# A change to a kernel

A Trainium2 kernel in Tile. Each change is traced through the code before it is run; then its result is given, and at the end why.

## The inputs

From the reference program:

~~~python
D_MODEL = 1024
BATCH = 1
SEQ = 512
DEPTH = 1
N_MIXERS = 2
N_META = 16
N_HEADS = 16
HEAD_DIM = D_MODEL // N_HEADS
N_IDX_HEADS = 8
IDX_DIM = 64
TOPK_MAX = 256
Q_BLOCK = 128
REL_BUCKETS = 32
REL_MAX_DIST = 128
CONV_WIDTH = 31
D_FF = -(-8 * D_MODEL // (3 * 256)) * 256
LN_EPS = 1e-5
DEEPNORM_ALPHA = (2 * DEPTH) ** 0.25
DEEPNORM_BETA = (8 * DEPTH) ** -0.25
N_ATTN_LAYERS = (DEPTH + N_MIXERS - 1) // N_MIXERS
N_CONV_LAYERS = DEPTH // N_MIXERS
ATTN_W = N_HEADS * HEAD_DIM
SPLITS = [ATTN_W, 2 * ATTN_W, 3 * ATTN_W,
          3 * ATTN_W + N_IDX_HEADS * IDX_DIM,
          3 * ATTN_W + N_IDX_HEADS * IDX_DIM + IDX_DIM]
IN_W = SPLITS[-1] + N_IDX_HEADS
kernel_name = "hybrid_dsa_conformer_deepnorm"
_drawn_inputs = setup_inputs
def setup_inputs(seed: int = 0) -> dict:
    key = jax.random.key(seed)
    ks = jax.random.split(key, 24)
    nrm = lambda k, shape, s: jax.random.normal(k, shape, jnp.float32) * s
    D = D_MODEL
    col_scale = jnp.ones((IN_W,), jnp.float32).at[2 * ATTN_W:3 * ATTN_W].set(DEEPNORM_BETA)
    return {
        "x": nrm(ks[0], (BATCH, SEQ, D), 1.0),
        "meta_tokens": nrm(ks[1], (N_META, D), 1.0),
        "rel_bias": nrm(ks[2], (REL_BUCKETS, N_HEADS), 0.5),
        "w_in_attn": nrm(ks[3], (N_ATTN_LAYERS, D, IN_W), D ** -0.5) * col_scale,
        "w_o_attn": nrm(ks[4], (N_ATTN_LAYERS, ATTN_W, D), ATTN_W ** -0.5 * DEEPNORM_BETA),
        "w_pw1": nrm(ks[5], (N_CONV_LAYERS, D, 2 * D), D ** -0.5),
        "b_pw1": nrm(ks[6], (N_CONV_LAYERS, 2 * D), 0.02),
        "w_dw": nrm(ks[7], (N_CONV_LAYERS, CONV_WIDTH, D), CONV_WIDTH ** -0.5),
        "b_dw": nrm(ks[8], (N_CONV_LAYERS, D), 0.02),
        "conv_ln_g": 1.0 + nrm(ks[9], (N_CONV_LAYERS, D), 0.02),
        "conv_ln_b": nrm(ks[10], (N_CONV_LAYERS, D), 0.02),
        "w_pw2": nrm(ks[11], (N_CONV_LAYERS, D, D), D ** -0.5 * DEEPNORM_BETA),
        "b_pw2": nrm(ks[12], (N_CONV_LAYERS, D), 0.02),
        "ln1_g": 1.0 + nrm(ks[13], (DEPTH, D), 0.02),
        "ln1_b": nrm(ks[14], (DEPTH, D), 0.02),
        "ffn_w_gate": nrm(ks[15], (DEPTH, D, D_FF), D ** -0.5),
        "ffn_w_up": nrm(ks[16], (DEPTH, D, D_FF), D ** -0.5),
        "ffn_w_down": nrm(ks[17], (DEPTH, D_FF, D), D_FF ** -0.5 * DEEPNORM_BETA),
        "ln2_g": 1.0 + nrm(ks[18], (DEPTH, D), 0.02),
        "ln2_b": nrm(ks[19], (DEPTH, D), 0.02),
    }
def setup_inputs(seed=0):
    import zlib
    import numpy as np
    out = dict(_drawn_inputs(seed))
    spreads = {}
    factors = {'rel_bias': 2.711, 'ln1_b': 2.746, 'ln2_g': 2.907, 'ln2_b': 2.842}
    for name, (base, spread) in spreads.items():
        noise = np.random.default_rng([zlib.crc32(name.encode()), seed]).standard_normal(out[name].shape)
        drawn = base * np.exp(spread * noise) if base else spread * noise
        out[name] = __import__('jax').numpy.asarray(drawn.astype(out[name].dtype))
    for name, factor in factors.items():
        out[name] = (out[name] * factor).astype(out[name].dtype)
    return out
~~~

## The kernel

This version passes the check below. Parts that the changes do not touch are left out, as marked.

~~~python
import math
from contextlib import ExitStack
import numpy as np
import concourse.bass as bass
import concourse.tile as tile
from concourse import mybir
from concourse._compat import with_exitstack
from concourse.masks import make_identity
F32 = mybir.dt.float32
F32R = mybir.dt.float32r
AF = mybir.ActivationFunctionType
ALU = mybir.AluOpType
PSUM = bass.MemoryType.PSUM
P = 128
D = 1024
T = 528
NM = 16
S = 512
NB = 4
KT = D // P
H = 16
HD = 64
NI = 8
DFF = 2816
NF = DFF // P
TOPK = 128
LN_EPS = 1e-5
ALPHA = 2.0 ** 0.25
IDX_SCALE = 8 ** -0.5 * 64 ** -0.5
BIG = 1e30
NONCAUSAL = -3.0e38
TAKEN = -3.3e38
W = [144 + 128 * b for b in range(NB)]
UNIT = 528
TAGS = {"mm": ("mm", 2), "S": ("S", 3), "pt": ("pt", 2), "av": ("av", 1)}
UNITS = {"u": 28, "kq": 14}
LGW, LGN = 1600, 2
LG_AT = {0: 0, 3: 272, 1: 800, 2: 1072}
META = (0, 3, 1, 2)
CHUNKS = (3,3,3)
NQ = 8
AHEAD = 2
BY_POOL = 3
SHARE = 640
WARM = 8
PIECES = 2
BESIDE = (0,0,1,1,1,1,1,1)
SKEW = 0
TOP_V, TOP_M, TOP_P = (4.8,1.0,0.6)
FILL0 = (5.3,4.0)
FILL = (2.3,2.0,1.3)
LATER = (2.4,1.4)
FEW = 4
SHARE1 = 128
SHARE2 = (256,256,0,256)
LATE = 3
LEAD, EARLY = 5, 4
TAIL = 4
REGIONS = [(1, 0, 0, 0, 272), (3, 0, 272, 0, 240), (0, 1, 0, 0, 144), (3, 1, 144, 240, 288), (2, 2, 0, 0, 400)]
BANK_W = [512, 432, 400]
class Logits:
    def __init__(self, x):
        self.x = x
    def at(self, b, lo, hi):
        return self.x[:, LG_AT[b] + lo : LG_AT[b] + hi]
    def blk(self, b):
        return self.at(b, 0, W[b])
    def meta(self):
        rows = self.x.rearrange("p (r c) -> p r c", r=2)[:, :, :544]
        return rows.rearrange("p r (s c) -> p r s c", s=2)[:, :, :, :NM]
class Rows:
    PLACE = {0: (0, 0), 1: (0, 144), 2: (1, 0), 3: (2, 0)}
    WIDTH = [416, 400, 528]
    def __init__(self, unit, name, tag="u"):
        self.t = [unit(f"{name}{i}", tag=tag) for i in range(3)]
    def at(self, b, lo, hi):
        i, off = self.PLACE[b]
        return self.t[i][:, off + lo : off + hi]
    def blk(self, b):
        return self.at(b, 0, W[b])
@with_exitstack
def trunk(ctx, tc, a, out):
    nc = tc.nc
    const = ctx.enter_context(tc.tile_pool(name="const", bufs=1))
    wp = ctx.enter_context(tc.tile_pool(name="wp", bufs=1))
    qp = ctx.enter_context(tc.tile_pool(name="qp", bufs=1))
    up = ctx.enter_context(tc.tile_pool(name="up", bufs=1))
    sm = ctx.enter_context(tc.tile_pool(name="sm", bufs=1))
    ps = ctx.enter_context(tc.tile_pool(name="ps", bufs=1, space=PSUM))
    dp = ctx.enter_context(tc.tile_pool(name="dp", bufs=1, space=bass.MemoryType.DRAM))
    def unit(name, dt=F32, tag="u"):
        return up.tile([P, UNIT], dt, name=name, tag=tag, bufs=UNITS[tag])
    def wide(name, dt=F32):
        return up.tile([P, LGW], dt, name=name, tag="lg", bufs=LGN)
    thirds = []
    def third(name, dt=F32):
        if not thirds or thirds[-1][1] == 3 or thirds[-1][2] != dt:
            thirds.append([wide(name, dt), 0, dt])
        x, i, _ = thirds[-1]
        thirds[-1][1] += 1
        return x[:, i * UNIT : (i + 1) * UNIT]
    def quad(name, n, dt=F32R):
        return qp.tile([P, 4 * UNIT], dt, name=name, tag="q", bufs=NQ)[:, : 4 * n].rearrange("p (j n) -> p j n", j=4)
    def bank(name, tag):
        tag, n = TAGS[tag]
        return ps.tile([P, 512], F32, name=name, tag=tag, bufs=n)
    def small(name, n, bufs=4, dt=F32):
        return sm.tile([P, n], dt, name=name, tag=f"sm{n}", bufs=bufs)
    def act_copy(o, i, scale=1.0):
        nc.scalar.activation(o, i, AF.Copy, scale=scale)
    def sub(eng, o, x, y):
        eng.tensor_tensor(out=o, in0=x, in1=y.bitcast(F32), op=ALU.subtract)
    def raw(name):
        return wp.tile([P, 1056], F32, name=name, tag="wraw", bufs=CHUNKS[0])
    def parted(hi, lo, x, eng):
        act_copy(hi, x)
        sub(eng, lo, x, hi)
    ENG = {"v": nc.vector, "p": nc.gpsimd}
# ... lines 119 to 126 left out
    loaded, split, owed = {}, {}, []
    def load(group, i):
        if i < len(group):
            nm, src, n, _ = group[i]
            if nm not in loaded:
                loaded[nm] = raw(f"r_{nm}")[:, :n]
                nc.sync.dma_start(loaded[nm], src)
    def cut(group, i, late=False):
        if i < len(group):
            nm, _, n, eng = group[i]
            if nm not in split:
                load(group, i)
                hi = wp.tile([P, 1024], F32R, name=f"h_{nm}", tag="whi", bufs=CHUNKS[1])[:, :n]
                lo = wp.tile([P, 1024], F32R, name=f"l_{nm}", tag="wlo", bufs=CHUNKS[2])[:, :n]
                act_copy(hi, loaded[nm])
                split[nm] = (hi, lo)
                if late:
                    for e, c0, c1 in ((nc.vector, 0, SHARE), (nc.gpsimd, SHARE, n)):
                        owed.append((e, lo[:, c0:c1], loaded[nm][:, c0:c1], hi[:, c0:c1]))
                else:
                    sub(ENG[eng], lo, loaded[nm], hi)
    def settle(*engs):
        for x in [x for x in owed if not engs or x[0] in engs]:
            sub(*x)
            owed.remove(x)
    def chunk(name):
        group, i = where[name]
        if name not in split:
            cut(group, i)
        settle()
        return split[name]
    def ahead(name, late=False):
        group, i = where[name]
        cut(group, i + 1, late)
        for j in range(2, AHEAD + 2):
            load(group, i + j)
    def rows_load(name, src, tag="u"):
        x = [unit(f"{name}r{k}", tag=tag)[:, :512] for k in range(KT)]
        for k in range(KT):
            nc.sync.dma_start(x[k], src[k])
        return x
    def rows_cut(name, x, k, eng):
        hi, lo = (unit(f"{name}{c}{k}", F32R)[:, :512] for c in "hl")
        parted(hi, lo, x[k], eng)
        return hi, lo
    ctx.enter_context(tc.manual_schedule())
    g_in, g_qk, g_ff = groups
    pieces = {}
    def piece_load(i, z):
        nm, src, n, _ = g_in[i]
        if z == 0:
            pieces[i] = raw(f"r_{nm}")[:, :n]
        n //= PIECES
        nc.sync.dma_start(pieces[i][:, z * n : z * n + n], src[:, z * n : z * n + n])
    def piece_cut(i, z):
        nm, _, n, _ = g_in[i]
        if z == 0:
            split[nm] = [wp.tile([P, 1024], F32R, name=f"{c}_{nm}", tag=f"w{t}", bufs=CHUNKS[j])[:, :n]
                         for j, c, t in ((1, "h", "hi"), (2, "l", "lo"))]
            loaded[nm] = pieces[i]
        n //= PIECES
        parted(*(x[:, z * n : z * n + n] for x in (*split[nm], pieces[i])), nc.vector)
# ... lines 189 to 198 left out
    ident = const.tile([P, P], F32, name="ident")
    make_identity(nc, ident)
    half_neg = const.tile([P, 1], F32, name="half_neg")
    nc.gpsimd.memset(half_neg, -0.5)
    hm = const.tile([P, KT, 48], F32R, name="hm")
    nc.gpsimd.memset(hm.bitcast(F32), 0.0)
    diag = const.tile([P, NB], F32, name="diag")
    nc.gpsimd.memset(diag, 0.0)
    for g, b in enumerate(META):
        nc.gpsimd.memset(diag[32 * g : 32 * g + 32, b : b + 1], 1.0)
    def mm3(o, terms):
        for i, (lh, ll, rh, rl) in enumerate(terms):
            nc.tensor.matmul(o, lh, rh, start=i == 0, stop=False)
            nc.tensor.matmul(o, lh, rl, start=False, stop=False)
            nc.tensor.matmul(o, ll, rh, start=False, stop=i == KT - 1)
            yield
    def run(steps):
        for _ in steps:
            pass
    def keys(pk, t0, t1, *heads):
        rows = [pk[64 * j : 64 * j + 64, : t1 - t0] for j in range(2)]
        for x, ka in zip(rows, heads):
            act_copy(ka[0:64, t0:t1], x)
        for x, ka in zip(rows, heads):
            sub(nc.vector, ka[64:128, t0:t1], x, ka[0:64, t0:t1])
    def swapped(ka, name):
        kb = unit(name, F32R, "kq")
        nc.sync.dma_start(kb[0:64, :].bitcast(F32), ka[64:128, :].bitcast(F32))
        nc.sync.dma_start(kb[64:128, :].bitcast(F32), ka[0:64, :].bitcast(F32))
        return kb
    def scores(q2, ka, kb, name):
        banks = [bank(f"{name}S{i}", "S") for i in range(3)]
        for b, i, c, k0, n in REGIONS:
            o = banks[i][:, c : c + n]
            nc.tensor.matmul(o, q2[:, b * P : (b + 1) * P], ka[:, k0 : k0 + n], start=True, stop=False)
            nc.tensor.matmul(o, q2[:, b * P : (b + 1) * P], kb[:, k0 : k0 + n], start=False, stop=True)
        return banks
    HALF = ((0, 264), (264, 528))
    def queries(pq, scale, names):
        rows = [pq[64 * j : 64 * j + 64, :] for j in range(2)]
        q2 = [unit(name, F32R, "kq") for name in names]
# ... lines 240 to 249 left out
    def project(name, n0, n1, o):
        wh, wl = chunk(name)
        return mm3(
            o, [(wh[:, k * P : (k + 1) * P], wl[:, k * P : (k + 1) * P], hTh[k][:, n0:n1], hTl[k][:, n0:n1]) for k in range(KT)]
        )
    def index_queries(i):
        pq = bank(f"p_qi{i}", "mm")
        yield from project(f"wqi{i}", NM, T, pq)
        qi[2 * i : 2 * i + 2] = queries(pq, 1.0, [f"qi{2 * i + j}" for j in range(2)])
    qi = []
    first = index_queries(0)
# ... lines 261 to 264 left out
    wh, wl = (x.rearrange("p (k n) -> p k n", k=KT) for x in split["wkw"])
# ... lines 266 to 299 left out
    def bias_rows():
# ... lines 301 to 303 left out
        rdram = dp.tile([H, 384], F32, name="rdram")
        nc.sync.dma_start(rdram, rsb[:H, :384])
        rbig = dp.tile([H, P, 384], F32, name="rbig")
# ... lines 307 to 322 left out
    def repeat(r):
        for x in again:
            nc.sync.dma_start(x[r : 2 * r].bitcast(F32), x[0:r].bitcast(F32))
        if r == 64:
            again.clear()
# ... lines 328 to 351 left out
    def between():
        for i in range(1, 4):
            yield from index_queries(i)
        for t in range(2):
            yield from value_block(0, t, wv)
    fill = between()
    for h in range(NI):
# ... lines 359 to 361 left out
        if h == 0:
# ... lines 363 to 367 left out
            wi = const.tile([P, NB * NI], F32, name="wi")
# ... lines 369 to 384 left out
    def causal(rows, b, fill):
        d = rows.at(b, NM + P * b, NM + P * (b + 1))
        nc.gpsimd.affine_select(d, d, [[-1, P]], ALU.is_ge, fill, base=0, channel_multiplier=1)
# ... lines 388 to 390 left out
    def masked(b):
        if b:
            nc.vector.tensor_scalar(score.blk(b), score.blk(b), -3.2e38, BIG, op0=ALU.is_gt, op1=ALU.mult)
            nc.vector.tensor_copy(bm.at(b, 0, W[b] - 256), mask.at(b, 0, W[b] - 256))
        else:
            nc.vector.tensor_scalar(score.blk(0), least[:, ::-1], -3.2e38, BIG, op0=ALU.is_lt, op1=ALU.mult)
            causal(mask, 0, BIG)
# ... lines 398 to 402 left out
        first = [0] + [SKEW * (b - 1) for b in range(1, NB)]
# ... lines 404 to 419 left out
    def top(us):
        budget[0] += 960 * us
        while budget[0] > 0:
            cost = next(steps, None)
            if cost is None:
                return
            budget[0] -= cost
# ... lines 427 to 468 left out
        due = 0.0
# ... lines 470 to 477 left out
    def bias_load(h):
        if h < H:
            tzs[h] = sm.tile([P, 256], F32, name=f"tz{h}", tag="tz", bufs=2)
            nc.sync.dma_start(
                tzs[h], bass.AP(tensor=rbig.tensor, offset=rbig.offset + h * P * 384 + 127, ap=[[383, P], [1, 256]])
            )
    def stream(late=True):
        group, i = g_qk, where[using[0]][1]
        n = sum(c[0] in split for c in group)
        if n < min(i + 3, where["wo3"][1]):
            cut(group, n, late)
            n += 1
        load(group, n)
        load(group, n + 1)
# ... lines 492 to 506 left out
    att = [None] * 8
    def bias(h, order=(1, 0, 3, 2)):
        if h < H:
            for b in order:
                n = min(W[b], 256)
                nc.gpsimd.tensor_tensor(
                    out=bm.at(b, W[b] - n, W[b]), in0=mask.at(b, W[b] - n, W[b]), in1=tzs[h][:, 256 - n :], op=ALU.add
                )
    def logits(h, banks, order):
        lg, mn = Logits(wide(f"lg{h}")), small(f"mn{h}", 5)
        for i in order:
# ... lines 518 to 524 left out
    def exps(lg, mn, den, n):
        b, i = ((1, 0), (0, 2), (3, 3), (2, 4))[n]
        nc.scalar.activation(
            lg.blk(b), lg.blk(b), AF.Exp, bias=mn[:, i : i + 1], scale=-1.0, accum_out=den[:, b : b + 1]
        )
    def normalise(h, lg, den, blocks=range(NB)):
        b0, b1 = min(blocks), max(blocks) + 1
        rec = small(f"rec{h}", 4)
        nc.vector.reciprocal(rec[:, b0:b1], den[:, b0:b1])
        for b in blocks:
            nc.gpsimd.tensor_tensor(
                out=lg.blk(b), in0=lg.blk(b), in1=rec[:, b : b + 1].to_broadcast([P, W[b]]), op=ALU.mult
            )
    PLAN = [
# ... lines 539 to 542 left out
    parts, metas = {}, {}
    def meta_parts(h, lg):
        x = metas[h] = sm.tile([P, P], F32R, name=f"mh{h}", tag="mh", bufs=1)
        xv = x.rearrange("p (r s t j) -> p r s t j", r=2, s=2, t=2)
        act_copy(xv[:, :, :, 0, :], lg.meta())
        nc.vector.tensor_tensor(
            out=xv[:, :, :, 1, :], in0=lg.meta(), in1=xv[:, :, :, 0, :].bitcast(F32), op=ALU.subtract
        )
    def turn(h, lg, n):
        pieces, cols = PLAN[n]
        pt = bank(f"pt{h}_{n}", "pt")
# ... lines 554 to 557 left out
        return pt
    def part(h, n, pt):
        pieces, cols = PLAN[n]
        hi = unit(f"pt{h}_{n}", F32R)
        lo = hi[:, 256:] if cols == 256 else unit(f"ptl{h}_{n}", F32R)
        act_copy(hi[:, :cols], pt[:, :cols])
        sub(nc.vector, lo[:, :cols], pt[:, :cols], hi[:, :cols])
        parts[h, n] = (hi[:, :cols], lo[:, :cols])
# ... lines 566 to 606 left out
    def projections():
        for p in range(2, 8):
            yield from pair(p)
        paired.append(True)
        yield from first_outputs()
    po = {}
    def out_terms(hf, k, b):
        bs = slice(b * P, (b + 1) * P)
        if hf == 0:
            wh, wl = (x[:, (k % 2) * 512 : (k % 2) * 512 + 512] for x in chunk(f"wo{k // 2}"))
        else:
            wh, wl = wo1[k]
        for i, (l, r) in enumerate(((ath[k], wh), (ath[k], wl), (atl[k], wh))):
            nc.tensor.matmul(po[hf, b], l[:, bs], r, start=k == 0 and i == 0, stop=k == KT - 1 and i == 2)
    def halved(most=8):
        n = KT if paired else FEW
        for _ in range(most):
            if len(ath) < min(n, ready[0] // 2):
                halves()
    def second_half(c):
# ... lines 627 to 629 left out
        hi = woq[-1][:, 2 * (c % 2) : 2 * (c % 2) + 2]
        act_copy(hi.rearrange("p j n -> p (j n)"), x)
        for j in range(2):
            k = 2 * c + j
            lo = (third(f"wol{k}", F32R) if 2 <= k < 5 else unit(f"wol{k}", F32R, "kq" if k < 2 else "u"))[:, :512]
            sub((nc.gpsimd, nc.vector)[c % 2], lo, x[:, 512 * j : 512 * j + 512], hi[:, j])
            wo1.append((hi[:, j], lo))
        load(g_qk, where[f"wr{c}"][1] + 2)
    def first_outputs():
        for b in range(2):
            po[0, b] = bank(f"po0{b}", "mm")
        for k in range(6):
            if k % 2 == 0:
                using[0] = f"wo{k // 2}"
            while len(ath) <= k:
                yield None
            for b in range(2):
                out_terms(0, k, b)
                yield 0.65
        while not free:
            yield None
        for b in (2, 3):
            po[0, b] = bank(f"po0{b}", "S")
        po[1, 0] = bank("po10", "S")
        for k in range(6):
            for b in (2, 3):
                out_terms(0, k, b)
                yield 0.65
            if k == 1:
                cut(g_qk, where["wo3"][1], True)
                load(g_qk, where["wr1"][1])
            if k > 1:
                second_half(k - 2)
        for k in range(6):
            out_terms(1, k, 0)
            yield 0.65
            if k == 0:
                gates.append(gate_load(0))
        for k in (6, 7):
            while len(ath) <= k:
                yield None
            for b in range(NB):
                out_terms(0, k, b)
                yield 0.65
                if k == 7:
                    residual(0, b)
    gates = []
    def gate_load(f):
        if f % 2:
            q = quad(f"gu{f}", 512, F32)
            x, y = (q[:, 2 * i : 2 * i + 2].rearrange("p j n -> p (j n)") for i in range(2))
        else:
            x, y = (raw(f"r_{c}{f}")[:, :1024] for c in ("wx", "wy"))
        nc.sync.dma_start(x, a["wx"][f])
        nc.sync.dma_start(y, a["wy"][f])
        return x, y
    paired, free, wo1, woq = [], [], [], []
    y, gb1 = [], {}
    def broadcast(names, tiles):
        for n in names:
            for hf in range(2):
                t = tiles[n, hf] = unit(f"{n}_{hf}", tag="kq")[:, :512]
                nc.sync.dma_start(t, a[n][:, hf * 512 : hf * 512 + 512].to_broadcast([P, 512]))
    def x_load():
        for b in range(NB):
            y.append([unit(f"y{b}{hf}", tag="kq")[:, :512] for hf in range(2)])
            for hf in range(2):
                nc.sync.dma_start(y[b][hf], a["x"][b * P : (b + 1) * P, hf * 512 : hf * 512 + 512])
    stats = [small(f"st{b}", 12) for b in range(NB)]
    def residual(hf, b):
        nc.vector.scalar_tensor_tensor(y[b][hf], y[b][hf], ALPHA, po[hf, b], op0=ALU.mult, op1=ALU.add)
        nc.vector.bn_stats(stats[b][:, 6 * hf : 6 * hf + 6], y[b][hf])
    rest = projections()
    due = [0.0]
    def fill(us):
        due[0] += us
        while due[0] > 0:
            cost = next(rest, None)
            if cost is None:
                return
            due[0] -= cost
    bias(0, (0, 1, 2, 3))
    last = None
    for h in range(H + 1):
        while h < H and h not in KB:
            fill(0.1)
        if h < H:
# ... lines 717 to 719 left out
        if h:
            t0, t1 = turn(h - 1, last, 0), turn(h - 1, last, 1)
        if h < H:
            now = logits(h, banks, range(5) if h else (2, 0, 4, 1, 3))
# ... lines 724 to 745 left out
        if h == 0:
            normalise(h, now[0], now[2])
            bias(1)
            stream()
            fill(FILL0[1])
            stream()
        else:
            fill((LATER if paired else FILL)[0])
        if h:
            t2 = turn(h - 1, last, 2)
        if 0 < h < H:
            normalise(h, now[0], now[2], (2, 3))
        settle()
        if h:
            part(h - 1, 2, t2)
            halved(2)
        fill((LATER if paired else FILL)[1])
        if h:
            values(h - 1)
            ready[0] = h
        stream()
        if h < H:
            last = now[0]
        if h == H - 2:
            x_load()
    settle()
    halved()
    fill(1000)
    def finish_norm(b, mv, name, gb, g, o, n):
        r, m = small(f"{name}r{b}", 1, bufs=6), small(f"{name}m{b}", 1, bufs=6)
        nc.vector.tensor_scalar(r, mv[:, 1:2], LN_EPS, None, op0=ALU.add)
        nc.gpsimd.tensor_tensor(out=r, in0=r, in1=half_neg, op=ALU.pow)
        nc.gpsimd.tensor_scalar(m, mv[:, 0:1], r, -1.0, op0=ALU.mult, op1=ALU.mult)
        z = y[b][1][:, n:]
        nc.scalar.activation(z, z, AF.Identity, scale=r, bias=m)
        nc.gpsimd.tensor_tensor(out=z, in0=z, in1=gb[g, 1][:, n:], op=ALU.mult)
        nc.gpsimd.tensor_tensor(out=z, in0=z, in1=gb[o, 1][:, n:], op=ALU.add)
        for q, n in ((0, 512), (1, n)):
            if not n:
                continue
            z = y[b][q][:, :n]
            nc.vector.scalar_tensor_tensor(z, z, mv[:, 0:1], gb[g, q][:, :n], op0=ALU.subtract, op1=ALU.mult)
            nc.vector.scalar_tensor_tensor(z, z, r, gb[o, q][:, :n], op0=ALU.mult, op1=ALU.add)
    quarter = {}
    HT = S // 2
    def halves_of(x):
        return x.rearrange("p (i n) -> p i n", i=2)
    def norm(b):
        mv = small(f"mv{b}", 2)
        nc.vector.bn_aggr(mv, stats[b])
        finish_norm(b, mv, "n", gb1, "g1", "b1", SHARE1)
    def turn_norm(b):
        for q in range(2):
            pt = bank(f"tz{b}{q}", "pt")
            for i in range(4):
                nc.tensor.transpose(pt[:, i * P : (i + 1) * P], y[b][q][:, i * P : (i + 1) * P], ident)
            if b % 2 == 0:
                quarter[b // 2, q] = [unit(f"q{b // 2}{q}{i}")[:, :512] for i in range(2)]
            for i in range(2):
                act_copy(
                    halves_of(quarter[b // 2, q][i])[:, :, b % 2 * P : b % 2 * P + P],
                    pt[:, i * 256 : i * 256 + 256].rearrange("p (i n) -> p i n", i=2),
                )
    left = {}
    def left_part(i, x):
        q = quad(f"s{i}", 512)
        hi, lo = (q[:, 2 * j : 2 * j + 2] for j in range(2))
        for j in range(2):
            act_copy(hi[:, j], x[j])
            sub(nc.vector, lo[:, j], x[j], hi[:, j])
        left[i] = [z.rearrange("p j (i n) -> p (j i) n", i=2) for z in (hi, lo)]
    def combine(eng, o, x, y, op):
        for j in range(2):
            eng.tensor_tensor(out=o[j], in0=x[j], in1=y[j], op=op)
    sums = {}
    def left_sum(i):
        if i == 5:
            sums[1] = [unit(f"S1{j}")[:, :512] for j in range(2)]
            combine(nc.vector, sums[1], quarter[1, 0], quarter[1, 1], ALU.add)
            left_part(5, sums[1])
        elif i == 6:
            sums[2] = [unit(f"S2{j}")[:, :512] for j in range(2)]
            combine(nc.gpsimd, sums[2], sums[1], quarter[0, 0], ALU.subtract)
            left_part(6, sums[2])
        elif i == 7:
            combine(nc.gpsimd, quarter[1, 0], quarter[0, 0], quarter[1, 0], ALU.subtract)
            left_part(7, quarter[1, 0])
        else:
            combine(nc.gpsimd, quarter[0, 1], quarter[0, 1], sums[2], ALU.subtract)
            left_part(3, quarter[0, 1])
    right, tsum = {}, {}
    def right_sum(f, i):
        if (f, i) in tsum:
            return
        x, y2 = gates[f]
        b11, b12, b21, b22 = x[:, :512], x[:, 512:], y2[:, :512], y2[:, 512:]
        if f not in tsum:
            tsum[f] = wide(f"T{f}")
        o = b21 if i == 4 else tsum[f][:, 512 * i - 512 : 512 * i]
        if i in (2, 4):
            right_sum(f, i // 2)
        u, v = {1: (b12, b11), 2: (b22, tsum[f][:, :512]), 3: (b22, b12), 4: (b21, tsum[f][:, 512:1024])}[i]
        nc.gpsimd.tensor_tensor(out=o, in0=u, in1=v, op=ALU.subtract)
        tsum[f, i] = o
    T_OF = {5: 1, 6: 2, 7: 3, 4: 4}
    def right_part(f, i):
        if i in T_OF:
            right_sum(f, T_OF[i])
            x = tsum[f, T_OF[i]]
        else:
            x = {1: gates[f][0][:, :512], 2: gates[f][1][:, :512], 3: gates[f][1][:, 512:]}[i]
        n = len(right)
        t = wp.tile([P, 1024], F32R, name=f"w{f}_{i}", tag=("whi", "wlo")[n % 2], bufs=CHUNKS[1 + n % 2])
        hi, lo = right[f, i] = (t[:, :512], t[:, 512:])
        act_copy(hi, x)
        sub(nc.vector, lo, x, hi)
        if i == 3 and f + 2 < NF:
            gates.append(gate_load(f + 2))
    pf = {}
    def product(f, i):
        where_to = {1: "a", 2: "a", 6: "b", 7: "b", 5: "d", 3: "d", 4: "e"}[i]
        first = i in (1, 6, 5, 4)
        if first:
            tag = {"a": "mm", "b": "S", "d": ("S", "av")[f % 2], "e": "pt"}[where_to]
            pf[f, where_to] = bank(f"p{where_to}{f}", tag)[:, :HT]
        o = pf[f, where_to]
        (wh, wl), (sh, sl) = right[f, i], left[i]
        for k in range(4):
            ks = slice(k * P, (k + 1) * P)
            for j, (l, r) in enumerate(((wh, sh), (wh, sl), (wl, sh))):
                nc.tensor.matmul(
                    o, l[:, ks], r[:, k], start=first and k + j == 0, stop=k == 3 and j == 2,
                    skip_group_check=not first,
                )
    hid, ev = [], {}
    def after(f, i):
        add = lambda o, x, y: nc.vector.tensor_tensor(out=o, in0=x, in1=y, op=ALU.add)
        lo, hi = slice(0, HT), slice(HT, S)
        if i == 1:
            ev[f, "m"] = unit(f"m{f}", tag="kq")
            act_copy(ev[f, "m"][:, lo], pf[f, "a"])
        elif i == 2:
            ev[f, "g"] = unit(f"sg{f}")
            nc.scalar.activation(ev[f, "g"][:, lo], pf[f, "a"], AF.Silu)
        elif i == 6:
            add(ev[f, "m"][:, hi], pf[f, "b"], ev[f, "m"][:, lo])
        elif i == 7:
            ev[f, "v"], ev[f, "u"] = unit(f"v{f}", tag="kq"), unit(f"uu{f}")
            add(ev[f, "v"][:, lo], pf[f, "b"], ev[f, "m"][:, lo])
            add(ev[f, "u"][:, hi], pf[f, "d"], ev[f, "v"][:, lo])
        elif i == 3:
            add(ev[f, "u"][:, lo], pf[f, "d"], ev[f, "m"][:, hi])
            hid.append(unit(f"hid{f}")[:, :S])
            nc.gpsimd.tensor_tensor(out=hid[f], in0=ev[f, "g"][:, :S], in1=ev[f, "u"][:, :S], op=ALU.mult)
        seen.add((f, i))
        if i in (4, 7) and {(f, 4), (f, 7)} <= seen:
            add(ev[f, "g"][:, hi], pf[f, "e"], ev[f, "v"][:, lo])
            nc.scalar.activation(ev[f, "g"][:, hi], ev[f, "g"][:, hi], AF.Silu)
    seen = set()
    order = [(0, 1), (1, 1), (0, 2), (1, 2)] + [(f, i) for i in (4, 5, 6, 7) for f in range(2)]
    order += [(0, 3), (2, 1), (1, 3)]
    for f in range(2, NF):
        order += [(f, 6), (f, 5), (f, 2), (f, 7), (f, 4)] + [(f + 1, 1)] * (f + 1 < NF) + [(f, 3)]
    prepared = [0]
    def prepare(n):
        for f, i in order[prepared[0] : n]:
            right_part(f, i)
        for f, i in order[n : n + EARLY]:
            if i in T_OF and f < len(gates) and (i != 4 or (f, 2) in right):
                right_sum(f, T_OF[i])
        prepared[0] = max(prepared[0], n)
    for b in range(NB):
        if b:
            po[1, b] = bank(f"po1{b}", "mm")
        for k in range(0 if b else 6, KT):
            out_terms(1, k, b)
            if b > 1 and k == LATE:
                turn_norm(b - 2)
        residual(1, b)
        norm(b)
        if b == 0:
            gates.append(gate_load(1))
        if b == 1:
            prepare(2)
    left_part(1, quarter[0, 0])
    left_part(2, quarter[0, 1])
    prepare(4)
    for n, (f, i) in enumerate(order):
        if n == 2:
            turn_norm(2)
        if n == 4:
            turn_norm(3)
            left_part(4, quarter[1, 1])
            left_sum(5)
            left_sum(6)
            left_sum(7)
            left_sum(3)
        prepare(min(n + LEAD, len(order)))
        product(f, i)
        if n:
            after(*order[n - 1])
    after(*order[-1])
    gb2 = {}
    broadcast(("g2", "b2"), gb2)
    parts2, pq4 = {}, []
    def hidden_parts(n):
        while len(parts2) < min(n, 2 * NF):
            i = len(parts2)
            if i % 4 == 0:
                pq4.append(quad(f"hp{i}", 512))
            x = pq4[-1][:, i % 4]
            z = hid[i % NF][:, i // NF * HT : i // NF * HT + HT]
            parts2[i // NF, i % NF] = (x[:, :HT], x[:, HT:])
            parted(x[:, :HT], x[:, HT:], z, nc.vector)
    last, kept = [], []
    def keep(f):
        i = (f - 1) // 4
        if f % 4 == 1 and i < TAIL:
            kept.append(raw(f"r_last{i}")[:, :1024])
            nc.sync.dma_start(kept[i], a["wd"][NF - TAIL + i])
        if f % 4 == 3 and i < TAIL:
            if i % 2 == 0:
                last.append((quad(f"wdh{i}", 512), quad(f"wdl{i}", 512)))
                last.append(last[-1])
            hi, lo = last[i] = tuple(
                x[:, 2 * (i % 2) : 2 * (i % 2) + 2].rearrange("p j n -> p (j n)") for x in last[i]
            )
            parted(hi, lo, kept[i], nc.vector)
    for th in range(2):
        outs = [(b, c, c + 512) for b in (2 * th, 2 * th + 1) for c in (0, 512)]
        tags = ("pt", "pt", "av", "S")
        if th:
            outs[3:] = [(3, 512, 768), (3, 768, 1024)]
            tags = ("mm", "mm", "S", "S", "S")
        pd = {o: bank(f"pd{o[0]}{o[1]}", t)[:, : o[2] - o[1]] for o, t in zip(outs, tags)}
        steps = [(f, o) for f in range(NF - TAIL) for o in outs] + [(f, o) for o in outs for f in range(NF - TAIL, NF)]
        done = {}
        for f, o in steps:
            b, c0, c1 = o
            if f < NF - TAIL:
                wh, wl = chunk(f"wd{th}_{f}")
                if o == outs[0]:
                    ahead(f"wd{th}_{f}")
                    if th == 0:
                        keep(f)
            else:
                wh, wl = last[f - NF + TAIL]
                if th == 0 and o == outs[0] and f < NF - 1:
                    i = where["wd1_0"][1] + f - NF + TAIL
                    cut(g_ff, i)
                    load(g_ff, i + 2)
            if o == outs[0]:
                hidden_parts(th * NF + f + 4)
            bs = slice(b % 2 * P, (b % 2 + 1) * P)
            xh, xl = parts2[th, f]
            for i, (l, r) in enumerate(((xh, wh), (xh, wl), (xl, wh))):
                nc.tensor.matmul(
                    pd[o], l[:, bs], r[:, c0:c1], start=f == 0 and i == 0, stop=f == NF - 1 and i == 2
                )
            if f < NF - 1:
                continue
            if b not in done:
                done[b] = (small(f"su{b}", 18, bufs=2), [])
            su, n = done[b]
            z = y[b][c0 // 512][:, c0 % 512 : c0 % 512 + c1 - c0]
            nc.vector.scalar_tensor_tensor(z, z, ALPHA, pd[o], op0=ALU.mult, op1=ALU.add)
            nc.vector.bn_stats(su[:, 6 * len(n) : 6 * len(n) + 6], z)
            n.append(z)
            if c1 < D:
                continue
            mv = small(f"mw{b}", 2)
            nc.vector.bn_aggr(mv, su[:, : 6 * len(n)])
            finish_norm(b, mv, "f", gb2, "g2", "b2", SHARE2[b])
            for q, lo, hi, eng in ((0, 0, 512, nc.sync), (1, 0, SHARE2[b], nc.scalar), (1, SHARE2[b], 512, nc.sync)):
                if lo < hi:
                    eng.dma_start(out[b * P : (b + 1) * P, q * 512 + lo : q * 512 + hi], y[b][q][:, lo:hi])
def _by_column(w, n):
    k = w.shape[0] // P
    return np.ascontiguousarray(w.reshape(k, P, n, P).transpose(2, 1, 0, 3).reshape(n, P, k * P))
def _by_row(w):
    return np.ascontiguousarray(w.reshape(KT, P, 2, 512).transpose(2, 0, 1, 3))
def _onehot():
    m = np.zeros((32, 384), np.float32)
    for i in range(384):
        d = max(255 - i, 0)
        b = d if d < 16 else min(16 + int(math.log(d / 16) / math.log(128 / 16) * 16), 31)
        m[31, i] += 1.0
        m[b, i] -= 1.0
    return m
def kernel(**inputs):
    import concourse.bacc as bacc
    from concourse.bass_utils import run_bass_kernel_spmd
    v = {k: np.asarray(inputs[k]) for k in inputs}
    w = v["w_in_attn"][0]
    h = np.concatenate([v["meta_tokens"], v["x"][0]], axis=0)
    gu = [_by_column(v[f"ffn_w_{c}"][0], NF) for c in ("gate", "up")]
    arrays = {
        "hT": h.T.reshape(KT, P, T),
# ... lines 1044 to 1049 left out
        "wq": _by_column(w[:, 0:1024], 8),
        "wk": _by_column(w[:, 1024:2048], 8),
        "wo4": _by_row(v["w_o_attn"][0]).reshape(2, 4, 2, P, 512).transpose(0, 1, 3, 2, 4).reshape(2, 4, P, 1024),
        "wx": np.concatenate([x[:, :, :512] for x in gu], axis=2),
        "wy": np.concatenate([x[:, :, 512:] for x in gu], axis=2),
        "wd": v["ffn_w_down"][0].reshape(NF, P, D),
        "g1": v["ln1_g"],
        "b1": v["ln1_b"],
        "g2": v["ln2_g"],
        "b2": v["ln2_b"],
    }
    nc = bacc.Bacc("TRN2", target_bir_lowering=False, num_devices=1)
    feed, aps = {}, {}
    for name, x in arrays.items():
        x = np.ascontiguousarray(x)
        feed[f"in_{name}"] = x
        aps[name] = nc.dram_tensor(f"in_{name}", x.shape, mybir.dt.from_np(x.dtype), kind="ExternalInput").ap()
    out = nc.dram_tensor("out", (S, D), F32, kind="ExternalOutput").ap()
    with tile.TileContext(nc, schedule_with_timeline_sim=True) as tc:
        trunk(tc, aps, out)
    r = run_bass_kernel_spmd(nc, [feed], core_ids=[0])
    return r.results[0]["out"].reshape(1, S, D)
~~~

## The check

Each version is built for the chip and then run in the instruction-level simulator with its race detector on. The run must end, and the outputs must be finite and agree with the reference within bounds. A version can fail by a data race, a semaphore race, a deadlock, NaN or inf, wrong values, a read of memory that it has not written, or a refusal by the build. The simulator fills memory that was never written with NaN and refuses most reads of bytes that still belong to an earlier tile. Tile gives a tile its slot at its first write; tiles of one tag take their slots in the order in which the code first writes them, while other ready work may be reordered; a deadlock over slots is found when the kernel is built. The race detector takes semaphore waits and drains, with what follows from them, as order. Queue order serves between TensorE's matmuls and transposes, except in the row-tile case below; on another engine it does not order a compute instruction's write after an earlier compute instruction's read, whatever the distance. It also counts as data races, when nothing orders them, two engines on one PSUM bank and 32-partition quadrant, reads included; two matmuls from different row tiles of one tiling mode into one bank and quadrant; and two Pool instructions in which different Q7 cores both read or both write the same 16 partitions, the cores being counted from each operand's start partition. A wait on an engine's compute instruction covers its earlier compute instructions. Most reads of SBUF or PSUM bytes last written under another tensor's name are refused, padding included.

## Change 1, to the kernel above

~~~diff
--- before.py
+++ after.py
@@ -54,7 +54,8 @@
 SHARE1 = 128
 SHARE2 = (256,256,0,256)
 LATE = 3
-LEAD, EARLY = 5, 4
+LEAD = 4
+LOAD_X, SUM_A, LOAD_Y, SUM_B, SUM_C = 20, 14, 10, 9, 4
 TAIL = 4
 REGIONS = [(1, 0, 0, 0, 272), (3, 0, 272, 0, 240), (0, 1, 0, 0, 144), (3, 1, 144, 240, 288), (2, 2, 0, 0, 400)]
 BANK_W = [512, 432, 400]
@@ -664,7 +665,8 @@
             out_terms(1, k, 0)
             yield 0.65
             if k == 0:
-                gates.append(gate_load(0))
+                load_x(0)
+                load_y(0)
         for k in (6, 7):
             while len(ath) <= k:
                 yield None
@@ -673,16 +675,20 @@
                 yield 0.65
                 if k == 7:
                     residual(0, b)
-    gates = []
-    def gate_load(f):
-        if f % 2:
-            q = quad(f"gu{f}", 512, F32)
-            x, y = (q[:, 2 * i : 2 * i + 2].rearrange("p j n -> p (j n)") for i in range(2))
+    upper, lower = {}, {}
+    def load_x(f):
+        upper[f] = raw(f"r_x{f}")[:, :1024]
+        nc.sync.dma_start(upper[f], a["wgu"][f][:, :1024])
+    def load_y(f):
+        if f < 2:
+            lower[f] = raw(f"r_y{f}")[:, :1024]
         else:
-            x, y = (raw(f"r_{c}{f}")[:, :1024] for c in ("wx", "wy"))
-        nc.sync.dma_start(x, a["wx"][f])
-        nc.sync.dma_start(y, a["wy"][f])
-        return x, y
+            if 2 not in lower:
+                lower[2] = quad("ry", 512, F32).rearrange("p j n -> p (j n)")
+                lower[3] = lower[2][:, 1024:]
+                lower[2] = lower[2][:, :1024]
+            lower[f] = lower[2 + f % 2]
+        nc.sync.dma_start(lower[f], a["wgu"][f][:, 1024:])
     paired, free, wo1, woq = [], [], [], []
     y, gb1 = [], {}
     def broadcast(names, tiles):
@@ -771,23 +777,36 @@
     settle()
     halved()
     fill(1000)
-    def finish_norm(b, mv, name, gb, g, o, n):
+    def finish_norm(b, mv, name, gb, g, o, n, end=False):
         r, m = small(f"{name}r{b}", 1, bufs=6), small(f"{name}m{b}", 1, bufs=6)
         nc.vector.tensor_scalar(r, mv[:, 1:2], LN_EPS, None, op0=ALU.add)
         nc.gpsimd.tensor_tensor(out=r, in0=r, in1=half_neg, op=ALU.pow)
-        nc.gpsimd.tensor_scalar(m, mv[:, 0:1], r, -1.0, op0=ALU.mult, op1=ALU.mult)
         z = y[b][1][:, n:]
-        nc.scalar.activation(z, z, AF.Identity, scale=r, bias=m)
-        nc.gpsimd.tensor_tensor(out=z, in0=z, in1=gb[g, 1][:, n:], op=ALU.mult)
-        nc.gpsimd.tensor_tensor(out=z, in0=z, in1=gb[o, 1][:, n:], op=ALU.add)
-        for q, n in ((0, 512), (1, n)):
-            if not n:
-                continue
-            z = y[b][q][:, :n]
-            nc.vector.scalar_tensor_tensor(z, z, mv[:, 0:1], gb[g, q][:, :n], op0=ALU.subtract, op1=ALU.mult)
-            nc.vector.scalar_tensor_tensor(z, z, r, gb[o, q][:, :n], op0=ALU.mult, op1=ALU.add)
+        if end:
+            nc.vector.tensor_scalar(m, mv[:, 0:1], -1.0, None, op0=ALU.mult)
+            nc.scalar.activation(z, z, AF.Identity, bias=m)
+            nc.gpsimd.tensor_tensor(out=z, in0=z, in1=gb[g, 1][:, n:], op=ALU.mult)
+        parts = [x for x in ((0, y[b][0]), (1, y[b][1][:, :n])) if n or not x[0]]
+        for q, x in parts:
+            w = x.shape[-1]
+            nc.vector.scalar_tensor_tensor(x, x, mv[:, 0:1], gb[g, q][:, :w], op0=ALU.subtract, op1=ALU.mult)
+        if not end:
+            nc.vector.tensor_scalar(m, mv[:, 0:1], r, -1.0, op0=ALU.mult, op1=ALU.mult)
+            nc.scalar.activation(z, z, AF.Identity, scale=r, bias=m)
+            nc.gpsimd.tensor_tensor(out=z, in0=z, in1=gb[g, 1][:, n:], op=ALU.mult)
+            nc.gpsimd.tensor_tensor(out=z, in0=z, in1=gb[o, 1][:, n:], op=ALU.add)
+        for q, x in parts:
+            w = x.shape[-1]
+            nc.vector.scalar_tensor_tensor(x, x, r, gb[o, q][:, :w], op0=ALU.mult, op1=ALU.add)
+        if end:
+            nc.vector.scalar_tensor_tensor(z, z, r, gb[o, 1][:, n:], op0=ALU.mult, op1=ALU.add)
     quarter = {}
     HT = S // 2
+    NAME = {(0, 0): 1, (0, 1): 2, (1, 0): 0, (1, 1): 4}
+    left = {}
+    def left_quad(i):
+        q = quad(f"s{i}", 512)
+        return [q[:, 2 * j : 2 * j + 2].rearrange("p j (i n) -> p (j i) n", i=2) for j in range(2)]
     def halves_of(x):
         return x.rearrange("p (i n) -> p i n", i=2)
     def norm(b):
@@ -795,25 +814,26 @@
         nc.vector.bn_aggr(mv, stats[b])
         finish_norm(b, mv, "n", gb1, "g1", "b1", SHARE1)
     def turn_norm(b):
+        half, at = b // 2, slice(b % 2 * P, b % 2 * P + P)
         for q in range(2):
             pt = bank(f"tz{b}{q}", "pt")
             for i in range(4):
                 nc.tensor.transpose(pt[:, i * P : (i + 1) * P], y[b][q][:, i * P : (i + 1) * P], ident)
             if b % 2 == 0:
-                quarter[b // 2, q] = [unit(f"q{b // 2}{q}{i}")[:, :512] for i in range(2)]
+                quarter[half, q] = [unit(f"q{half}{q}{i}")[:, :512] for i in range(2)]
+                left[NAME[half, q]] = left_quad(NAME[half, q])
+            ptv = pt.rearrange("p (i n) -> p i n", i=4)
+            hi, lo = (x[:, :, at] for x in left[NAME[half, q]])
+            act_copy(hi, ptv)
+            sub(nc.vector, lo, ptv, hi)
             for i in range(2):
-                act_copy(
-                    halves_of(quarter[b // 2, q][i])[:, :, b % 2 * P : b % 2 * P + P],
-                    pt[:, i * 256 : i * 256 + 256].rearrange("p (i n) -> p i n", i=2),
-                )
-    left = {}
+                act_copy(halves_of(quarter[half, q][i])[:, :, at], ptv[:, 2 * i : 2 * i + 2])
     def left_part(i, x):
-        q = quad(f"s{i}", 512)
-        hi, lo = (q[:, 2 * j : 2 * j + 2] for j in range(2))
+        left[i] = left_quad(i)
+        hi, lo = (z.rearrange("p (j i) n -> p j i n", i=2) for z in left[i])
         for j in range(2):
-            act_copy(hi[:, j], x[j])
-            sub(nc.vector, lo[:, j], x[j], hi[:, j])
-        left[i] = [z.rearrange("p j (i n) -> p (j i) n", i=2) for z in (hi, lo)]
+            act_copy(hi[:, j], halves_of(x[j]))
+            sub(nc.vector, lo[:, j], halves_of(x[j]), hi[:, j])
     def combine(eng, o, x, y, op):
         for j in range(2):
             eng.tensor_tensor(out=o[j], in0=x[j], in1=y[j], op=op)
@@ -826,62 +846,95 @@
         elif i == 6:
             sums[2] = [unit(f"S2{j}")[:, :512] for j in range(2)]
             combine(nc.gpsimd, sums[2], sums[1], quarter[0, 0], ALU.subtract)
+            combine(nc.gpsimd, quarter[1, 0], quarter[0, 0], quarter[1, 0], ALU.subtract)
             left_part(6, sums[2])
         elif i == 7:
-            combine(nc.gpsimd, quarter[1, 0], quarter[0, 0], quarter[1, 0], ALU.subtract)
             left_part(7, quarter[1, 0])
         else:
-            combine(nc.gpsimd, quarter[0, 1], quarter[0, 1], sums[2], ALU.subtract)
+            combine(nc.vector, quarter[0, 1], quarter[0, 1], sums[2], ALU.subtract)
             left_part(3, quarter[0, 1])
+    whole = [(0, q, half) for half in range(2) for q in ("11", "21", "12", "22")]
+    order = whole[:4] + [(1, 1)] + whole[4:]
+    order += [(1, 2), (2, 1)] + [(1, i) for i in (5, 6, 7, 4, 3)]
+    for f in range(2, NF):
+        order += [(f, i) for i in (5, 6, 2, 7)] + [(f + 1, 1)] * (f + 1 < NF) + [(f, 4), (f, 3)]
+    base = [order.index((f, 5)) if f else 0 for f in range(NF)]
     right, tsum = {}, {}
-    def right_sum(f, i):
-        if (f, i) in tsum:
+    def plus(o, f, c0, c1):
+        nc.gpsimd.dma_start(o, a["wgu"][f][:, c0:c1], accum_op=ALU.add)
+    def sums_a(f):
+        t = wide(f"T{f}")
+        act_copy(t[:, :1024], upper[f], scale=-1.0)
+        plus(t[:, :1024], f, 512, 1536)
+        tsum[f, 5], tsum[f, 7], tsum[f, 6] = t[:, :512], t[:, 512:1024], t[:, 1024:1536]
+    def sums_b(f):
+        act_copy(tsum[f, 6], tsum[f, 5], scale=-1.0)
+        plus(tsum[f, 6], f, 1024, 1536)
+    def sums_c(f):
+        tsum[f, 4] = unit(f"T4{f}", tag="kq")[:, :512]
+        act_copy(tsum[f, 4], tsum[f, 6], scale=-1.0)
+        plus(tsum[f, 4], f, 1536, 2048)
+    def due(n):
+        for f in range(2, NF):
+            for back, what in ((LOAD_X, load_x), (LOAD_Y, load_y)):
+                if n == base[f] - back or n == 0 and base[f] - back < 0:
+                    what(f)
+        for f in range(1, NF):
+            for back, what in ((SUM_A, sums_a), (SUM_B, sums_b), (SUM_C, sums_c)):
+                if n == base[f] - back:
+                    what(f)
+    SLICES = {"11": (0, 0), "12": (0, 512), "22": (1, 0), "21": (1, 512)}
+    FACTOR = {1: "11", 2: "21", 3: "22"}
+    def right_part(f, i):
+        if (f, i) in right:
             return
-        x, y2 = gates[f]
-        b11, b12, b21, b22 = x[:, :512], x[:, 512:], y2[:, :512], y2[:, 512:]
-        if f not in tsum:
-            tsum[f] = wide(f"T{f}")
-        o = b21 if i == 4 else tsum[f][:, 512 * i - 512 : 512 * i]
-        if i in (2, 4):
-            right_sum(f, i // 2)
-        u, v = {1: (b12, b11), 2: (b22, tsum[f][:, :512]), 3: (b22, b12), 4: (b21, tsum[f][:, 512:1024])}[i]
-        nc.gpsimd.tensor_tensor(out=o, in0=u, in1=v, op=ALU.subtract)
-        tsum[f, i] = o
-    T_OF = {5: 1, 6: 2, 7: 3, 4: 4}
-    def right_part(f, i):
-        if i in T_OF:
-            right_sum(f, T_OF[i])
-            x = tsum[f, T_OF[i]]
+        if i in (4, 5, 6, 7):
+            x = tsum[f, i]
         else:
-            x = {1: gates[f][0][:, :512], 2: gates[f][1][:, :512], 3: gates[f][1][:, 512:]}[i]
+            c, at = SLICES[FACTOR.get(i, i)]
+            x = (upper, lower)[c][f][:, at : at + 512]
         n = len(right)
         t = wp.tile([P, 1024], F32R, name=f"w{f}_{i}", tag=("whi", "wlo")[n % 2], bufs=CHUNKS[1 + n % 2])
         hi, lo = right[f, i] = (t[:, :512], t[:, 512:])
         act_copy(hi, x)
         sub(nc.vector, lo, x, hi)
-        if i == 3 and f + 2 < NF:
-            gates.append(gate_load(f + 2))
     pf = {}
-    def product(f, i):
+    def terms(o, w, s, first, last):
+        (wh, wl), (sh, sl) = w, s
+        for k in range(4):
+            ks = slice(k * P, (k + 1) * P)
+            for j, (l, r) in enumerate(((wh, sh), (wh, sl), (wl, sh))):
+                nc.tensor.matmul(
+                    o, l[:, ks], r[:, k], start=first and k + j == 0, stop=last and k == 3 and j == 2,
+                    skip_group_check=not (first and last),
+                )
+    def product(f, i, half=None):
+        if half is not None:
+            c = "gu"["12".index(i[1])]
+            if (f, c) not in pf:
+                pf[f, c] = bank(f"p{c}{f}", {"g": "mm", "u": "S"}[c])
+            o = pf[f, c][:, half * HT : half * HT + HT]
+            token = {(0, "1"): 1, (0, "2"): 2, (1, "1"): 0, (1, "2"): 4}[half, i[0]]
+            terms(o, right[f, i], left[token], i[0] == "1", i[0] == "2")
+            return
         where_to = {1: "a", 2: "a", 6: "b", 7: "b", 5: "d", 3: "d", 4: "e"}[i]
         first = i in (1, 6, 5, 4)
         if first:
             tag = {"a": "mm", "b": "S", "d": ("S", "av")[f % 2], "e": "pt"}[where_to]
             pf[f, where_to] = bank(f"p{where_to}{f}", tag)[:, :HT]
-        o = pf[f, where_to]
-        (wh, wl), (sh, sl) = right[f, i], left[i]
-        for k in range(4):
-            ks = slice(k * P, (k + 1) * P)
-            for j, (l, r) in enumerate(((wh, sh), (wh, sl), (wl, sh))):
-                nc.tensor.matmul(
-                    o, l[:, ks], r[:, k], start=first and k + j == 0, stop=k == 3 and j == 2,
-                    skip_group_check=not first,
-                )
-    hid, ev = [], {}
-    def after(f, i):
+        terms(pf[f, where_to], right[f, i], left[i], first, True)
+    hid, ev = {}, {}
+    def after(f, i, half=None):
         add = lambda o, x, y: nc.vector.tensor_tensor(out=o, in0=x, in1=y, op=ALU.add)
         lo, hi = slice(0, HT), slice(HT, S)
-        if i == 1:
+        if half is not None:
+            if (half, i) == (1, "21"):
+                ev[f, "g"] = unit(f"sg{f}")
+                nc.scalar.activation(ev[f, "g"][:, :S], pf[f, "g"], AF.Silu)
+            elif (half, i) == (1, "22"):
+                hid[f] = unit(f"hid{f}")[:, :S]
+                nc.vector.tensor_tensor(out=hid[f], in0=ev[f, "g"][:, :S], in1=pf[f, "u"], op=ALU.mult)
+        elif i == 1:
             ev[f, "m"] = unit(f"m{f}", tag="kq")
             act_copy(ev[f, "m"][:, lo], pf[f, "a"])
         elif i == 2:
@@ -893,27 +946,29 @@
             ev[f, "v"], ev[f, "u"] = unit(f"v{f}", tag="kq"), unit(f"uu{f}")
             add(ev[f, "v"][:, lo], pf[f, "b"], ev[f, "m"][:, lo])
             add(ev[f, "u"][:, hi], pf[f, "d"], ev[f, "v"][:, lo])
+        elif i == 4:
+            add(ev[f, "g"][:, hi], pf[f, "e"], ev[f, "v"][:, lo])
+            nc.scalar.activation(ev[f, "g"][:, hi], ev[f, "g"][:, hi], AF.Silu)
         elif i == 3:
             add(ev[f, "u"][:, lo], pf[f, "d"], ev[f, "m"][:, hi])
-            hid.append(unit(f"hid{f}")[:, :S])
-            nc.gpsimd.tensor_tensor(out=hid[f], in0=ev[f, "g"][:, :S], in1=ev[f, "u"][:, :S], op=ALU.mult)
-        seen.add((f, i))
-        if i in (4, 7) and {(f, 4), (f, 7)} <= seen:
-            add(ev[f, "g"][:, hi], pf[f, "e"], ev[f, "v"][:, lo])
-            nc.scalar.activation(ev[f, "g"][:, hi], ev[f, "g"][:, hi], AF.Silu)
-    seen = set()
-    order = [(0, 1), (1, 1), (0, 2), (1, 2)] + [(f, i) for i in (4, 5, 6, 7) for f in range(2)]
-    order += [(0, 3), (2, 1), (1, 3)]
-    for f in range(2, NF):
-        order += [(f, 6), (f, 5), (f, 2), (f, 7), (f, 4)] + [(f + 1, 1)] * (f + 1 < NF) + [(f, 3)]
+            hid[f] = unit(f"hid{f}")[:, :S]
+            nc.vector.tensor_tensor(out=hid[f], in0=ev[f, "g"][:, :S], in1=ev[f, "u"][:, :S], op=ALU.mult)
     prepared = [0]
     def prepare(n):
-        for f, i in order[prepared[0] : n]:
-            right_part(f, i)
-        for f, i in order[n : n + EARLY]:
-            if i in T_OF and f < len(gates) and (i != 4 or (f, 2) in right):
-                right_sum(f, T_OF[i])
+        for x in order[prepared[0] : n]:
+            right_part(*x[:2])
         prepared[0] = max(prepared[0], n)
+    parts2, pq4 = {}, []
+    def hidden_parts(n):
+        while len(parts2) < min(n, 2 * NF):
+            i = len(parts2)
+            if i % 4 == 0:
+                pq4.append(quad(f"hp{i}", 512))
+            x = pq4[-1][:, i % 4]
+            z = hid[i % NF][:, i // NF * HT : i // NF * HT + HT]
+            parts2[i // NF, i % NF] = (x[:, :HT], x[:, HT:])
+            parted(x[:, :HT], x[:, HT:], z, nc.vector)
+    load_x(1)
     for b in range(NB):
         if b:
             po[1, b] = bank(f"po1{b}", "mm")
@@ -924,39 +979,39 @@
         residual(1, b)
         norm(b)
         if b == 0:
-            gates.append(gate_load(1))
+            prepare(2)
         if b == 1:
-            prepare(2)
-    left_part(1, quarter[0, 0])
-    left_part(2, quarter[0, 1])
-    prepare(4)
-    for n, (f, i) in enumerate(order):
-        if n == 2:
+            prepare(4)
+            load_y(1)
+            sums_a(1)
+    for n, x in enumerate(order):
+        if n == 1:
             turn_norm(2)
         if n == 4:
             turn_norm(3)
-            left_part(4, quarter[1, 1])
+        prepare(min(n + LEAD, len(order)))
+        due(n)
+        if n == 5:
             left_sum(5)
+        if n == 6:
             left_sum(6)
+        if n == 7:
             left_sum(7)
+        if n == 9:
             left_sum(3)
-        prepare(min(n + LEAD, len(order)))
-        product(f, i)
+        product(*x)
         if n:
             after(*order[n - 1])
+        if n == len(order) - 8:
+            load(g_ff, 0)
+            load(g_ff, 1)
+        if n == len(order) - 4:
+            hidden_parts(4)
+        if n == len(order) - 2:
+            cut(g_ff, 0)
     after(*order[-1])
     gb2 = {}
     broadcast(("g2", "b2"), gb2)
-    parts2, pq4 = {}, []
-    def hidden_parts(n):
-        while len(parts2) < min(n, 2 * NF):
-            i = len(parts2)
-            if i % 4 == 0:
-                pq4.append(quad(f"hp{i}", 512))
-            x = pq4[-1][:, i % 4]
-            z = hid[i % NF][:, i // NF * HT : i // NF * HT + HT]
-            parts2[i // NF, i % NF] = (x[:, :HT], x[:, HT:])
-            parted(x[:, :HT], x[:, HT:], z, nc.vector)
     last, kept = [], []
     def keep(f):
         i = (f - 1) // 4
@@ -1015,7 +1070,7 @@
                 continue
             mv = small(f"mw{b}", 2)
             nc.vector.bn_aggr(mv, su[:, : 6 * len(n)])
-            finish_norm(b, mv, "f", gb2, "g2", "b2", SHARE2[b])
+            finish_norm(b, mv, "f", gb2, "g2", "b2", SHARE2[b], b == NB - 1)
             for q, lo, hi, eng in ((0, 0, 512, nc.sync), (1, 0, SHARE2[b], nc.scalar), (1, SHARE2[b], 512, nc.sync)):
                 if lo < hi:
                     eng.dma_start(out[b * P : (b + 1) * P, q * 512 + lo : q * 512 + hi], y[b][q][:, lo:hi])
@@ -1050,8 +1105,7 @@
         "wq": _by_column(w[:, 0:1024], 8),
         "wk": _by_column(w[:, 1024:2048], 8),
         "wo4": _by_row(v["w_o_attn"][0]).reshape(2, 4, 2, P, 512).transpose(0, 1, 3, 2, 4).reshape(2, 4, P, 1024),
-        "wx": np.concatenate([x[:, :, :512] for x in gu], axis=2),
-        "wy": np.concatenate([x[:, :, 512:] for x in gu], axis=2),
+        "wgu": np.concatenate([gu[0][:, :, :512], gu[1][:, :, :512], gu[1][:, :, 512:], gu[0][:, :, 512:]], axis=2),
         "wd": v["ffn_w_down"][0].reshape(NF, P, D),
         "g1": v["ln1_g"],
         "b1": v["ln1_b"],
~~~

### Trace

1. The diff, hunk by hunk.
- Constants: LEAD 5→4, EARLY removed, back-offsets 20/14/10/9/4 added.
- `gate_load` becomes `load_x` (tag wraw, 3 slots) and `load_y` (wraw for f<2, then one q-tag quad "ry" split in two).
- `finish_norm` is rewritten with an `end` form.
- `turn_norm` writes `left` quads directly from the PSUM bank. `left_part` uses `left_quad`.
- `combine` for quarter[1,0] moves to case 6; the last combine moves to the Vector engine.
- `order` is new: f=0 becomes a plain product in halves, f=1 is `(1, 2), (2, 1)` then `(5, 6, 7, 4, 3)`. `base` is taken from it.
- T sums become ACT negations plus accumulating DMAs from `wgu` (tag lg, 2 slots; T4 in kq).
- `product`/`after` gain `half`; `hid` becomes a dict; `hidden_parts`, loads and the first wd cut move earlier.
- `wgu` = [b11, b12, b22, b21].

2. Sums algebra. `upper` = [b11,b12] and `lower` = [b22,b21]. `sums_a` writes −[b11,b12] to t[:, :1024], then adds columns 512:1536 = [b12,b22], giving T1 = b12−b11 and T3 = b22−b12. `sums_b` gives b22−T1, and `sums_c` gives b21−T2. These equal the old subtractions. The accumulating DMA is issued from gpsimd; the Trainium skill's DMA page ties accumulate to that path, and it warns that another access to the same bytes must wait. Tile's tracked overlaps supply those waits: negation, DMA, and reader all name T{f}. Closed.

3. `turn_norm` shapes. A left quad half is [P,4,256]; `x[:, :, at]` is [P,4,128], as is `ptv`. Do ACT and Vector collide on the pt bank? `act_copy(hi, ptv)`, `sub(..., ptv, hi)` and the later copies use the same PSUM tile, and Tile serialises same-bank pairs of engines. NAME maps quarters to 1, 2, 0, 4; `token` uses half0→1,2 and half1→0,4. Consistent.

4. Order by index. 0–3: (0,11),(0,21),(0,12),(0,22) of half 0; 4: (1,1); 5–8: half 1; 9: (1,2); 10: (2,1); 11: (1,5); 12: (1,6); 13: (1,7); 14: (1,4); 15: (1,3). Then f=2 starts at 16: (2,5),(2,6),(2,2),(2,7),(3,1),(2,4),(2,3). base[1]=11, base[2]=16, base[3]=23, base[21]=149; the length is 155.

5. wraw slots. x0, y0, x1 fill three. y1 follows `prepare(4)`, which has read all of x0. x2 at n=0 follows y0's last cut. x3 at n=3 follows x1's cut (n=1) and `sums_a(1)`. x4 at n=10 follows x2's cut at n=7. x5 at n=17 follows (3,1), which is cut in that trip before `due`. Closed.

6. whi/wlo slots, three each. The first four cuts live until indices 5 to 8. Cut 6, (2,1), is made at n=7 and takes the slot of (1,1), last used at 4. Cut 9 at n=10 takes that of (0,22), last used at 8. Thereafter six cuts separate reuses with a lead of four. `cut(g_ff, 0)` at n=153 reuses slots whose products are at 149 and 150. Closed.

7. Quads. s1, s2, s0, s4, s5, ry, s6, s7 make eight; s3 at n=9 can take s0, last read at index 7. hp0 at n=151 can take s1, last read at 146. ry's halves: `load_y(4)` comes at n=20, after (2,3) is cut at n=19. How many quads `halves` holds during the loop over b is left out, so s1 and s2 there cannot be counted.

8. lg slots: T1 at b==1, T2 at n=2, T3 at n=23−14=9. Is T1 dead by then? Its last reader is `right_part(1,7)`, index 13, cut when n+4 ≥ 14, that is n=10. So T3's first write is issued one trip before T1's last read. In steady state the two fall in one trip with the cut first: T4 at n=16 against (2,7), index 19, cut at n=16. For T3, the cut of (1,7) needs only T1's finished T3 slice and a free wlo slot, so it is ready work and may be taken ahead of the blocked write. A deadlock is possible only if ACT is held strictly to code order, and the rule given lets other ready work be reordered.

9. PSUM for f=0. pg0 is in mm, pa1 in mm, pu0 in S. pa2 at index 10 takes pg0 after the Silu issued at n=7. The second half's start clears flags over the bank, not data, as the Trainium skill's PSUM page says, and half 0's group has ended by then. Closed.

10. Accumulating banks for f=1. `where_to` sends 6 and 7 to the same bank "b"; 7 is not `first`, so it adds onto M6. `after(f, 6)` must take M6 alone: `add(ev[f, "m"][:, hi], pf[f, "b"], ev[f, "m"][:, lo])`. When is it issued? The loop runs `product(*x)`, then `after(*order[n - 1])`. At n=13, product (1,7) is issued first and `after(1,6)` second. Tile follows program order, so the add waits for the matmuls of (1,7) and reads M6+M7.

11. Does another line separate them? For f=2, 6 is at 17, 2 at 18, 7 at 19: `after(2,6)` is issued at n=18, ahead of product (2,7). The old order had (1,6) at 9 and (1,7) at 11. Only f=1 has 6 and 7 adjacent. So `ev[1,"m"][:, hi]` = M1+M6+M7.

12. Consequence. `after(1,7)` correctly forms v = M6+M7+M1. But `after(1,3)` forms `add(ev[f, "u"][:, lo], pf[f, "d"], ev[f, "m"][:, hi])`, whose m should be M1+M6. The up projection for 256 tokens of hidden block 1 carries a spurious M7. M7 is an ordinary product of activation differences and weight differences, comparable to the result itself. The block feeds `hid[1]`, 128 of 2816 hidden channels, then the down projection and the final norm with its enlarged gain. Everything is finite, written and ordered.

13. Other places. bank "d" is read by `after(1,7)` at n=14 before (1,3) at 15; bank "a" by `after(1,1)` at n=5 before 9. `finish_norm` computes m before z is scaled in both forms, and r is ready before its use on Vector; with `end`, (z−mean)·g·r+b holds. The `hid` entries that `hidden_parts(4)` reads, `hid[0]` to `hid[3]`, all exist before it.

14. Weighing. The M7 error occurs on every schedule that builds. The lg overlap at n=9 is only possible as a deadlock, since the needed cut may move ahead. The forecast is a completed run with finite but wrong outputs; a build deadlock on the lg tag is the second possibility.

Verdict before the run: it gives wrong values (chance of passing: 3 in 100).

### Result

The version deadlocked.

~~~text
DeadlockException: Deadlock detected!
Tile r_x5_4132 (needed by I-4133, InstDMACopy from kernel.py::681) is waiting for a slot of tag 'wraw' of pool 'wp' (bufs=3); all of that tag's slots are held by r_x3_3829, r_x4_3997, r_y1_3628.
Tile T3_3970 (needed by I-3971, InstActivation from kernel.py::111) is waiting for a slot of tag 'lg' of pool 'up' (bufs=2); all of that tag's slots are held by T1_3630, T2_3813.
If the tiles on a line above must be live at the same time, raise bufs= for their tag or give some of them another tag.
  line 1122, in kernel: with tile.TileContext(nc, schedule_with_timeline_sim=True) as tc:
~~~

## Trying a fix

Step 8 found T3's wait on T1 and T2; under `manual_schedule`, `(1, 7)`'s ACT cut stays behind it, likely holding r_y1 against r_x5. T3 must follow that cut at n=10. Steps 10 to 12 found the spurious M7; swapping 5 and 6 separates 6 from 7.

~~~diff
--- before.py
+++ after.py
@@ -56,5 +56,5 @@
 LATE = 3
 LEAD = 4
-LOAD_X, SUM_A, LOAD_Y, SUM_B, SUM_C = 20, 14, 10, 9, 4
+LOAD_X, SUM_A, LOAD_Y, SUM_B, SUM_C = 20, 13, 10, 9, 4
 TAIL = 4
 REGIONS = [(1, 0, 0, 0, 272), (3, 0, 272, 0, 240), (0, 1, 0, 0, 144), (3, 1, 144, 240, 288), (2, 2, 0, 0, 400)]
@@ -856,5 +856,5 @@
     whole = [(0, q, half) for half in range(2) for q in ("11", "21", "12", "22")]
     order = whole[:4] + [(1, 1)] + whole[4:]
-    order += [(1, 2), (2, 1)] + [(1, i) for i in (5, 6, 7, 4, 3)]
+    order += [(1, 2), (2, 1)] + [(1, i) for i in (6, 5, 7, 4, 3)]
     for f in range(2, NF):
         order += [(f, i) for i in (5, 6, 2, 7)] + [(f + 1, 1)] * (f + 1 < NF) + [(f, 4), (f, 3)]
~~~

`sums_a(3)` comes at n=10, after `prepare(14)`; later T tiles also follow the cut that frees their slot. `base[1]` becomes 12, so `sums_b(1)` at n=3 and `sums_c(1)` at n=8 still precede their cuts at 8 and 11. `after(1, 6)` now follows product `(1, 5)` and precedes `(1, 7)`. The wraw, whi and wlo counts still fit. The remaining risk is a hidden fault in the accumulating DMAs or in left-out lines; a pass is likelier. Chance of passing: 85 in 100.

The patched version passed the check.

The run confirms that the patched version builds and passes; it was not run on a chip. The patch cures the slot cycle by putting T3's fill behind T1's last cut. It gives up one trip of lead in `sums_a` for each f from 2 on, though only f = 3 needed it. No run tested the swap of `(1, 5)` and `(1, 6)` alone, so that hunk rests on the code.

## Why change 1 failed

Where an engine is held to code order, a fill that waits for a slot must not stand ahead, on its engine, of a read of the tile that holds the slot, nor ahead of anything that such a read waits for. Here T3's fill and the first read of T1 by the cut of `(1, 7)` are both `act_copy`, and that cut's last read of T1, the `sub` on the Vector engine, needs the `hi` which its `act_copy` writes. Step 8 let the cut pass the blocked fill. The message shows T1 still held while T3 waits, so the cut was not taken earlier and each waits for the other; the printed call is likely why it was not moved ahead. The wait for r_x5 likely follows from it, as `(1, 3)`, which still reads r_y1, is cut after the blocked copy.

In the starting kernel `right_sum` was called early only when `f < len(gates)`, and `gate_load(f + 2)` came only after the cut with `i == 3`, behind every T read of that f.

The second fault is one of values: a read of a partial sum must be issued before the next product adds to its bank. The old order had other products between 6 and 7 of each f.

On a chip. The build stops while the instructions are being ordered, so no program exists and nothing reaches a chip.

The trace in hindsight. Step 8 found the place and the numbers, then weighed them wrongly: "it is ready work and may be taken ahead of the blocked write". The general allowance for reordering was applied without checking `ctx.enter_context(tc.manual_schedule())`, which is printed, although the step itself named the condition, ACT held to code order. A fill one trip ahead of the last cut, with both slots taken, should have been the finding.

Step 14 repeats the error by ranking a value fault above a stop in the build. Step 5 checks the wraw slots only on the assumption that the cuts proceed.

The second fault, in steps 10 to 12, holds by the code, though the build stopped before any values were computed.

To carry over. When a fill is moved to a fixed trip under `tc.manual_schedule()`, check for the first trips as well as the steady ones that no read of the tile whose slot it takes, on whatever engine, stands behind the fill on the fill's engine or waits for something that does; do not rely on reordering to close a gap of one trip.
